# Re-staging of the SSD and RG-LRU side work across the attention pipeline steps on TensorE, ScalarE and VectorE

A Trainium2 kernel in raw Bass, reviewed for correctness before it was run.

## The reference

~~~python
import jax, jax.numpy as jnp
from jax import lax
import numpy as np
D_MODEL = 1024
BATCH = 1
SEQ = 256
DEPTH = 2
D_MIX = D_MODEL
GROUP_W = D_MIX // 4
ROPE_THETA = 500000.0
NORM_EPS = 1e-6
Q_BLOCK = 128
NEG = -1e30
FORCE = 1e4
F32 = jnp.float32
MLA_HEADS = 4
MLA_NOPE = 64
MLA_ROPE = 32
MLA_V = GROUP_W // MLA_HEADS
MLA_Q_RANK = 192
MLA_KV_RANK = 128
NSA_HEADS = 4
NSA_HD = GROUP_W // NSA_HEADS
NSA_ROT = NSA_HD // 4
CMP_STRIDE = 16
CMP_LEN = 2 * CMP_STRIDE
SEL_LEN = 64
SEL_TOPN = 16
WINDOW = 512
LRU_W = GROUP_W
LRU_BLOCKS = 4
LRU_BW = LRU_W // LRU_BLOCKS
LRU_C = 8.0
CONV_W = 4
SSD_HEADS = 4
SSD_HD = GROUP_W // SSD_HEADS
SSD_GROUPS = 2
SSD_STATE = 128
SSD_CHUNK = 128
SSD_DI = SSD_HEADS * SSD_HD
SSD_XBC = SSD_DI + 2 * SSD_GROUPS * SSD_STATE
MLA_COLS = MLA_Q_RANK + MLA_KV_RANK + MLA_ROPE
NSA_COLS = NSA_HEADS * NSA_HD + 6 * NSA_HD + 3 * NSA_HEADS
LRU_COLS = 2 * LRU_W
SSD_COLS = SSD_DI + SSD_XBC + SSD_HEADS
IN_COLS = MLA_COLS + NSA_COLS + LRU_COLS + SSD_COLS
D_FF = 3584
N_EXPERTS = 8
TOP_K = 2
N_DENSE = (DEPTH + 1) // 2
N_MOE = DEPTH // 2
kernel_name = 'hybrid_mla_nsa_rglru_ssd_moe'
def rms_norm(x, g):
    xf = x.astype(F32)
    y = xf * lax.rsqrt(jnp.mean(xf * xf, axis=-1, keepdims=True) + NORM_EPS)
    return (y * g.astype(F32)).astype(x.dtype)
def rope_tables(positions, rot_dim):
    inv = ROPE_THETA ** (-jnp.arange(0, rot_dim, 2, dtype=F32) / rot_dim)
    ang = positions.astype(F32)[:, None] * inv[None, :]
    return jnp.cos(ang), jnp.sin(ang)
def apply_rope(x, cos, sin, rot_dim):
    half = rot_dim // 2
    xf = x.astype(F32)
    x1, x2, xp = xf[..., :half], xf[..., half:rot_dim], xf[..., rot_dim:]
    c, s = cos[None, :, None, :], sin[None, :, None, :]
    return jnp.concatenate([x1 * c - x2 * s, x2 * c + x1 * s, xp], axis=-1).astype(x.dtype)
def causal_dwconv(x, w, b):
    K, C = w.shape
    y = lax.conv_general_dilated(x, w[:, None, :].astype(x.dtype), window_strides=(1,),
                                 padding=[(K - 1, 0)], dimension_numbers=('NWC', 'WIO', 'NWC'),
                                 feature_group_count=C)
    return y + b.astype(x.dtype)
def swiglu(h, wg, wu, wd):
    return (jax.nn.silu(h @ wg) * (h @ wu)) @ wd
def causal_attention_blocks(q, k, v, scale):
    B, S, H, Dk = q.shape
    nb = S // Q_BLOCK
    qb = q.reshape(B, nb, Q_BLOCK, H, Dk).transpose(1, 0, 2, 3, 4)
    kf, vf = k.astype(F32), v.astype(F32)
    kpos = jnp.arange(S)
    def one(args):
        i, qi = args
        s = jnp.einsum('bqhd,bkhd->bhqk', qi.astype(F32), kf) * scale
        qpos = i * Q_BLOCK + jnp.arange(Q_BLOCK)
        s = jnp.where(kpos[None, :] <= qpos[:, None], s, NEG)
        p = jax.nn.softmax(s, axis=-1)
        return jnp.einsum('bhqk,bkhd->bqhd', p, vf)
    o = lax.map(one, (jnp.arange(nb), qb))
    return o.transpose(1, 0, 2, 3, 4).reshape(B, S, H, v.shape[-1])
def mla_mixer(u, cos, sin, q_norm, w_uq, kv_norm, w_ukv):
    B, S, _ = u.shape
    c_q = u[..., :MLA_Q_RANK]
    c_kv = u[..., MLA_Q_RANK:MLA_Q_RANK + MLA_KV_RANK]
    k_pe = u[..., MLA_Q_RANK + MLA_KV_RANK:][:, :, None, :]
    q = (rms_norm(c_q, q_norm) @ w_uq).reshape(B, S, MLA_HEADS, MLA_NOPE + MLA_ROPE)
    kv = (rms_norm(c_kv, kv_norm) @ w_ukv).reshape(B, S, MLA_HEADS, MLA_NOPE + MLA_V)
    q = jnp.concatenate([q[..., :MLA_NOPE], apply_rope(q[..., MLA_NOPE:], cos, sin, MLA_ROPE)], axis=-1)
    k_pe = jnp.broadcast_to(apply_rope(k_pe, cos, sin, MLA_ROPE), (B, S, MLA_HEADS, MLA_ROPE))
    k = jnp.concatenate([kv[..., :MLA_NOPE], k_pe.astype(kv.dtype)], axis=-1)
    v = kv[..., MLA_NOPE:]
    o = causal_attention_blocks(q, k, v, (MLA_NOPE + MLA_ROPE) ** -0.5)
    return o.reshape(B, S, MLA_HEADS * MLA_V)
def nsa_mixer(u, cos, sin, cmp_pe, w_cmp):
    B, S, _ = u.shape
    H, d = NSA_HEADS, NSA_HD
    q = apply_rope(u[..., :H * d].reshape(B, S, H, d), cos, sin, NSA_ROT)
    kvs = u[..., H * d:H * d + 6 * d].reshape(B, S, 6, d)
    gates = jax.nn.sigmoid(u[..., H * d + 6 * d:].astype(F32)).reshape(B, S, H, 3)
    keys = apply_rope(kvs[:, :, 0::2], cos, sin, NSA_ROT)
    vals = kvs[:, :, 1::2]
    scale = d ** -0.5
    nc = S // CMP_STRIDE - 1
    def compress(t, pe, w):
        ch = t.reshape(B, S // CMP_STRIDE, CMP_STRIDE, d)
        blk = jnp.concatenate([ch[:, :-1], ch[:, 1:]], axis=2)
        return ((blk + pe).reshape(B, nc, CMP_LEN * d) @ w).astype(F32)
    kc = compress(keys[:, :, 0], cmp_pe[0], w_cmp[0])
    vc = compress(vals[:, :, 0], cmp_pe[1], w_cmp[1])
    cmp_start = jnp.arange(nc) * CMP_STRIDE
    cmp_last = cmp_start + CMP_LEN - 1
    n_sel = S // SEL_LEN
    n_top = min(SEL_TOPN, n_sel)
    ks_blk = keys[:, :, 1].astype(F32).reshape(B, n_sel, SEL_LEN, d)
    vs_blk = vals[:, :, 1].astype(F32).reshape(B, n_sel, SEL_LEN, d)
    sel_start = jnp.arange(n_sel) * SEL_LEN
    overlap = ((cmp_start[:, None] <= sel_start[None, :] + SEL_LEN - 1)
               & (cmp_last[:, None] >= sel_start[None, :])).astype(F32)
    kw_pad = jnp.pad(keys[:, :, 2].astype(F32), ((0, 0), (WINDOW, 0), (0, 0)))
    vw_pad = jnp.pad(vals[:, :, 2].astype(F32), ((0, 0), (WINDOW, 0), (0, 0)))
    nb = S // Q_BLOCK
    qb = q.reshape(B, nb, Q_BLOCK, H, d).transpose(1, 0, 2, 3, 4)
    gb = gates.reshape(B, nb, Q_BLOCK, H, 3).transpose(1, 0, 2, 3, 4)
    jj = jnp.arange(n_sel)
    woff = jnp.arange(WINDOW + Q_BLOCK)
    def one(args):
        i, qi, gi = args
        qf = qi.astype(F32)
        qpos = i * Q_BLOCK + jnp.arange(Q_BLOCK)
        m_c = cmp_last[None, :] <= qpos[:, None]
        s_c = jnp.einsum('bqhd,bnd->bhqn', qf, kc) * scale
        p_c = jax.nn.softmax(jnp.where(m_c, s_c, NEG), axis=-1) * m_c
        o_c = jnp.einsum('bhqn,bnd->bqhd', p_c, vc)
        imp = jnp.einsum('bhqn,nj->bqj', p_c, overlap)
        cur = qpos // SEL_LEN
        forced = (jj[None, :] == 0) | (jj[None, :] == cur[:, None]) | (jj[None, :] == cur[:, None] - 1)
        imp = jnp.where(jj[None, :] <= cur[:, None], imp + FORCE * forced, NEG)
        top_v, idx = lax.top_k(imp, n_top)
        ok = top_v > 0.5 * NEG
        ksg = jax.vmap(lambda kb, ix: kb[ix])(ks_blk, idx)
        vsg = jax.vmap(lambda vb, ix: vb[ix])(vs_blk, idx)
        tok = idx[..., None] * SEL_LEN + jnp.arange(SEL_LEN)
        m_s = (tok <= qpos[None, :, None, None]) & ok[..., None]
        s_s = jnp.einsum('bqhd,bqnkd->bhqnk', qf, ksg) * scale
        s_s = jnp.where(m_s[:, None], s_s, NEG)
        p_s = jax.nn.softmax(s_s.reshape(B, H, Q_BLOCK, -1), axis=-1).reshape(s_s.shape)
        o_s = jnp.einsum('bhqnk,bqnkd->bqhd', p_s, vsg)
        kwi = lax.dynamic_slice_in_dim(kw_pad, i * Q_BLOCK, WINDOW + Q_BLOCK, axis=1)
        vwi = lax.dynamic_slice_in_dim(vw_pad, i * Q_BLOCK, WINDOW + Q_BLOCK, axis=1)
        kpos = i * Q_BLOCK - WINDOW + woff
        m_w = ((kpos[None, :] <= qpos[:, None]) & (kpos[None, :] > qpos[:, None] - WINDOW)
               & (kpos[None, :] >= 0))
        s_w = jnp.einsum('bqhd,bkd->bhqk', qf, kwi) * scale
        p_w = jax.nn.softmax(jnp.where(m_w, s_w, NEG), axis=-1)
        o_w = jnp.einsum('bhqk,bkd->bqhd', p_w, vwi)
        return gi[..., 0:1] * o_c + gi[..., 1:2] * o_s + gi[..., 2:3] * o_w
    o = lax.map(one, (jnp.arange(nb), qb, gb))
    return o.transpose(1, 0, 2, 3, 4).reshape(B, S, H * d)
def rglru_mixer(u, conv_w, conv_b, w_gate, b_gate, lam):
    B, S, _ = u.shape
    xb = causal_dwconv(u[..., :LRU_W], conv_w, conv_b).astype(F32)
    gbr = u[..., LRU_W:].astype(F32)
    xblk = xb.reshape(B, S, LRU_BLOCKS, LRU_BW)
    g = jnp.einsum('bsnc,gncd->gbsnd', xblk, w_gate.astype(F32)).reshape(2, B, S, LRU_W)
    g = g + b_gate.astype(F32)[:, None, None, :]
    r, i_g = jax.nn.sigmoid(g[0]), jax.nn.sigmoid(g[1])
    log_a = -LRU_C * r * jax.nn.softplus(-lam.astype(F32))
    a = jnp.exp(log_a)
    b = jnp.sqrt(jnp.maximum(-jnp.expm1(2.0 * log_a), 0.0)) * (i_g * xb)
    def comb(e1, e2):
        a1, b1 = e1
        a2, b2 = e2
        return a1 * a2, a2 * b1 + b2
    _, h = lax.associative_scan(comb, (a, b), axis=1)
    return h * jax.nn.gelu(gbr)
def segsum(x):
    T = x.shape[-1]
    xx = jnp.broadcast_to(x[..., None], x.shape + (T,))
    xx = jnp.where(jnp.tril(jnp.ones((T, T), bool), -1), xx, 0.0)
    cs = jnp.cumsum(xx, axis=-2)
    return jnp.where(jnp.tril(jnp.ones((T, T), bool), 0), cs, -jnp.inf)
def ssd_chunked(xdt, dA, Bm, Cm):
    B, S, H, P = xdt.shape
    N = Bm.shape[-1]
    L = SSD_CHUNK
    c = S // L
    x = xdt.reshape(B, c, L, H, P)
    Bc = Bm.reshape(B, c, L, H, N)
    Cc = Cm.reshape(B, c, L, H, N)
    a = dA.reshape(B, c, L, H).transpose(0, 3, 1, 2)
    a_cs = jnp.cumsum(a, axis=-1)
    Lm = jnp.exp(segsum(a))
    scores = jnp.einsum('bclhn,bcshn->bhcls', Cc, Bc) * Lm
    y_diag = jnp.einsum('bhcls,bcshp->bclhp', scores, x)
    decay_states = jnp.exp(a_cs[..., -1:] - a_cs)
    states = jnp.einsum('bclhn,bhcl,bclhp->bchpn', Bc, decay_states, x)
    states = jnp.concatenate([jnp.zeros_like(states[:, :1]), states], axis=1)
    decay_chunk = jnp.exp(segsum(jnp.pad(a_cs[..., -1], ((0, 0), (0, 0), (1, 0)))))
    states = jnp.einsum('bhzc,bchpn->bzhpn', decay_chunk, states)[:, :-1]
    y_off = jnp.einsum('bclhn,bchpn,bhcl->bclhp', Cc, states, jnp.exp(a_cs))
    return (y_diag + y_off).reshape(B, S, H, P)
def ssd_mixer(u, conv_w, conv_b, dt_bias, a_log, d_skip, norm_g):
    B, S, _ = u.shape
    z = u[..., :SSD_DI].astype(F32)
    xbc = jax.nn.silu(causal_dwconv(u[..., SSD_DI:SSD_DI + SSD_XBC], conv_w, conv_b).astype(F32))
    dt = u[..., SSD_DI + SSD_XBC:].astype(F32)
    gn = SSD_GROUPS * SSD_STATE
    xs = xbc[..., :SSD_DI].reshape(B, S, SSD_HEADS, SSD_HD)
    rep = SSD_HEADS // SSD_GROUPS
    Bm = jnp.repeat(xbc[..., SSD_DI:SSD_DI + gn].reshape(B, S, SSD_GROUPS, SSD_STATE), rep, axis=2)
    Cm = jnp.repeat(xbc[..., SSD_DI + gn:].reshape(B, S, SSD_GROUPS, SSD_STATE), rep, axis=2)
    dt = jax.nn.softplus(dt + dt_bias.astype(F32))
    A = -jnp.exp(a_log.astype(F32))
    y = ssd_chunked(xs * dt[..., None], dt * A, Bm, Cm)
    y = y + xs * d_skip.astype(F32)[:, None]
    y = y.reshape(B, S, SSD_DI) * jax.nn.silu(z)
    return rms_norm(y, norm_g)
def moe_ffn(h, router, w_gate, w_up, w_down):
    B, S, D = h.shape
    t = h.reshape(B * S, D)
    logits = (t @ router).astype(F32)
    top_v, idx = lax.top_k(logits, TOP_K)
    wts = jax.nn.softmax(top_v, axis=-1)
    gate = jnp.sum(jax.nn.one_hot(idx, N_EXPERTS, dtype=F32) * wts[..., None], axis=1)
    out = jnp.zeros((B * S, D), F32)
    for e in range(N_EXPERTS):
        out = out + gate[:, e:e + 1] * swiglu(t, w_gate[e], w_up[e], w_down[e]).astype(F32)
    return out.reshape(B, S, D)
def setup_inputs(seed: int = 0) -> dict:
    key = jax.random.key(seed)
    ks = iter(jax.random.split(key, 40))
    nrm = lambda shape, scale: jax.random.normal(next(ks), shape, F32) * scale
    gain = lambda shape: 1.0 + 0.02 * jax.random.normal(next(ks), shape, F32)
    L = DEPTH
    u_a = jax.random.uniform(next(ks), (L, LRU_W), F32, 0.9, 0.999)
    s_a = u_a ** (1.0 / LRU_C)
    dt0 = jnp.exp(jax.random.uniform(next(ks), (L, SSD_HEADS), F32, np.log(1e-3), np.log(1e-1)))
    return {
        'x': jax.random.normal(next(ks), (BATCH, SEQ, D_MODEL), F32),
        'positions': jnp.arange(SEQ, dtype=jnp.int32),
        'norm_mix': gain((L, D_MODEL)),
        'w_in': nrm((L, D_MODEL, IN_COLS), D_MODEL ** -0.5),
        'mla_q_norm': gain((L, MLA_Q_RANK)),
        'mla_w_uq': nrm((L, MLA_Q_RANK, MLA_HEADS * (MLA_NOPE + MLA_ROPE)), MLA_Q_RANK ** -0.5),
        'mla_kv_norm': gain((L, MLA_KV_RANK)),
        'mla_w_ukv': nrm((L, MLA_KV_RANK, MLA_HEADS * (MLA_NOPE + MLA_V)), MLA_KV_RANK ** -0.5),
        'nsa_cmp_pe': nrm((L, 2, CMP_LEN, NSA_HD), 0.02),
        'nsa_w_cmp': nrm((L, 2, CMP_LEN * NSA_HD, NSA_HD), (CMP_LEN * NSA_HD) ** -0.5),
        'lru_conv_w': nrm((L, CONV_W, LRU_W), CONV_W ** -0.5),
        'lru_conv_b': nrm((L, LRU_W), 0.01),
        'lru_w_gate': nrm((L, 2, LRU_BLOCKS, LRU_BW, LRU_BW), LRU_BW ** -0.5),
        'lru_b_gate': nrm((L, 2, LRU_W), 0.01),
        'lru_lambda': jnp.log(s_a / (1.0 - s_a)),
        'ssd_conv_w': nrm((L, CONV_W, SSD_XBC), CONV_W ** -0.5),
        'ssd_conv_b': nrm((L, SSD_XBC), 0.01),
        'ssd_dt_bias': dt0 + jnp.log(-jnp.expm1(-dt0)),
        'ssd_a_log': jnp.log(jax.random.uniform(next(ks), (L, SSD_HEADS), F32, 1.0, 16.0)),
        'ssd_d': gain((L, SSD_HEADS)),
        'group_norm': gain((L, 4, GROUP_W)),
        'w_out': nrm((L, D_MIX, D_MODEL), D_MIX ** -0.5),
        'norm_ffn': gain((L, D_MODEL)),
        'ffn_w_gate': nrm((N_DENSE, D_MODEL, D_FF), D_MODEL ** -0.5),
        'ffn_w_up': nrm((N_DENSE, D_MODEL, D_FF), D_MODEL ** -0.5),
        'ffn_w_down': nrm((N_DENSE, D_FF, D_MODEL), D_FF ** -0.5),
        'moe_router': nrm((N_MOE, D_MODEL, N_EXPERTS), D_MODEL ** -0.5),
        'moe_w_gate': nrm((N_MOE, N_EXPERTS, D_MODEL, D_FF), D_MODEL ** -0.5),
        'moe_w_up': nrm((N_MOE, N_EXPERTS, D_MODEL, D_FF), D_MODEL ** -0.5),
        'moe_w_down': nrm((N_MOE, N_EXPERTS, D_FF, D_MODEL), D_FF ** -0.5),
        'norm_final': gain((D_MODEL,)),
    }
def reference(x, positions, norm_mix, w_in, mla_q_norm, mla_w_uq, mla_kv_norm, mla_w_ukv,
              nsa_cmp_pe, nsa_w_cmp, lru_conv_w, lru_conv_b, lru_w_gate, lru_b_gate, lru_lambda,
              ssd_conv_w, ssd_conv_b, ssd_dt_bias, ssd_a_log, ssd_d, group_norm, w_out, norm_ffn,
              ffn_w_gate, ffn_w_up, ffn_w_down, moe_router, moe_w_gate, moe_w_up, moe_w_down,
              norm_final):
    cos_m, sin_m = rope_tables(positions, MLA_ROPE)
    cos_n, sin_n = rope_tables(positions, NSA_ROT)
    o1 = MLA_COLS
    o2 = o1 + NSA_COLS
    o3 = o2 + LRU_COLS
    h_res = x
    for l in range(DEPTH):
        h = rms_norm(h_res, norm_mix[l])
        u = h @ w_in[l]
        y_a = mla_mixer(u[..., :o1], cos_m, sin_m, mla_q_norm[l], mla_w_uq[l], mla_kv_norm[l], mla_w_ukv[l])
        y_b = nsa_mixer(u[..., o1:o2], cos_n, sin_n, nsa_cmp_pe[l], nsa_w_cmp[l])
        y_c = rglru_mixer(u[..., o2:o3], lru_conv_w[l], lru_conv_b[l], lru_w_gate[l], lru_b_gate[l], lru_lambda[l])
        y_d = ssd_mixer(u[..., o3:], ssd_conv_w[l], ssd_conv_b[l], ssd_dt_bias[l], ssd_a_log[l], ssd_d[l],
                        group_norm[l, 3])
        g = group_norm[l]
        y = jnp.concatenate([rms_norm(y_a, g[0]), rms_norm(y_b, g[1]), rms_norm(y_c, g[2]), y_d], axis=-1)
        h_res = h_res + y @ w_out[l]
        h = rms_norm(h_res, norm_ffn[l])
        if l % 2 == 0:
            f = swiglu(h, ffn_w_gate[l // 2], ffn_w_up[l // 2], ffn_w_down[l // 2])
        else:
            f = moe_ffn(h, moe_router[l // 2], moe_w_gate[l // 2], moe_w_up[l // 2], moe_w_down[l // 2])
        h_res = h_res + f
    return rms_norm(h_res, norm_final).astype(x.dtype)
_drawn_inputs = setup_inputs
def setup_inputs(seed=0):
    import zlib
    import numpy as np
    out = dict(_drawn_inputs(seed))
    spreads = {}
    factors = {'mla_q_norm': 3.422,
     'lru_b_gate': 8.0,
     'ssd_conv_b': 4.398,
     'ssd_d': 3.514,
     'norm_final': 2.942}
    for name, (base, spread) in spreads.items():
        noise = np.random.default_rng([zlib.crc32(name.encode()), seed]).standard_normal(out[name].shape)
        drawn = base * np.exp(spread * noise) if base else spread * noise
        out[name] = __import__('jax').numpy.asarray(drawn.astype(out[name].dtype))
    for name, factor in factors.items():
        out[name] = (out[name] * factor).astype(out[name].dtype)
    return out
~~~

## The kernel before

This version passed the check below.

Parts that the change does not touch are left out, as marked.

~~~python
from contextlib import ExitStack
import numpy as np
import concourse.bass as bass
from concourse import mybir
F32 = mybir.dt.float32
F32R = mybir.dt.float32r
I32 = mybir.dt.int32
U32 = mybir.dt.uint32
ALU = mybir.AluOpType
ACT = mybir.ActivationFunctionType
AX = mybir.AxisListType
P = 128
ROPE_THETA = 500000.0
EPS = 1e-6
NEG = -1e30
MLA_H, NOPE, ROPE, QR, KVR = 4, 64, 32, 192, 128
QK = NOPE + ROPE
HD, NROT, NH = 64, 16, 4
CSTRIDE, CLEN = 16, 32
SSD_H, SSD_G = 4, 2
GW = 256
RING = 7
SLOT = 2048
FC = 512
SPLIT = 3
W_OUT_ORDER = (2, 3, 0, 1)
def trunk(nc, x, positions, norm_mix, w_in, mla_q_norm, mla_w_uq, mla_kv_norm, mla_w_ukv, nsa_cmp_pe,
# ... lines 28 to 30 left out
    D = x.shape[2]
    S = x.shape[1]
    L = norm_mix.shape[0]
    TB = S // P
    KT = D // P
    FF = ffn_w_gate.shape[2]
    NCH = FF // FC
    FT = FC // P
    NE = moe_w_gate.shape[1]
    NC = S // CSTRIDE - 1
    O_NSA = QR + KVR + ROPE
    O_LRU = O_NSA + NH * HD + 6 * HD + 3 * NH
    O_SSD = O_LRU + 2 * GW
    O_XBC = O_SSD + GW
    O_DT = O_XBC + 3 * GW
    IN = O_DT + SSD_H
    assert L == 2 and TB == 2 and KT == 8 and FF % FC == 0 and w_in.shape[2] == IN
    assert S // 64 <= 16 and S <= 512
    UA = 512
    UB = O_LRU - UA
    UT = O_LRU + SSD_H
    MIX_SLOTS, FFN_SLOTS = 14, 6 * NCH
    assert MIX_SLOTS % RING == 0 and FFN_SLOTS % RING == 0
    BASE_MIX = [0, MIX_SLOTS + FFN_SLOTS]
    BASE_FFN = [MIX_SLOTS, 2 * MIX_SLOTS + FFN_SLOTS]
    JOBS = NE + 3
    JT = JOBS + 1
    ctx = ExitStack()
    with ctx:
        def sb(name, shape, dt=F32):
            return ctx.enter_context(nc.sbuf_tensor(name, shape, dt))
        def sem(name):
            return ctx.enter_context(nc.semaphore(name))
# ... lines 64 to 102 left out
        WORK = 24832
# ... lines 104 to 188 left out
        lth = hn[:, 0, :].rearrange("p (i t) -> p i t", i=4)
        lt1, lt2 = (hn[:, 1, i * 2 * S:(i + 1) * 2 * S].rearrange("p (i t) -> p i t", i=2) for i in range(2))
        lrstd = lt2[:, 0, :]
        la, ld, lb, lgate = (hT[:, 2 * i:2 * i + 2, :] for i in range(4))
        yT = hT
        used[0] = in_scratch
# ... lines 195 to 221 left out
        banks = [ctx.enter_context(nc.psum_tensor(f"bank{i}", [P, 512], F32)) for i in range(8)]
# ... lines 223 to 238 left out
        lru_conv, ssd_conv = sem("lru_conv"), sem("ssd_conv")
        lru_vec, lru_act, ssd_vec, ssd_act = sem("lru_vec"), sem("lru_act"), sem("ssd_vec"), sem("ssd_act")
        dec_ready = sem("dec_ready")
        hi_ready, lo_ready, units_used = sem("hi_ready"), sem("lo_ready"), sem("units_used")
# ... lines 243 to 259 left out
        N_PROW = 12
        N_MISC = 3 + 2 + 2
# ... lines 262 to 269 left out
        AJ = [(br, tb) for br in ("mla", "sel", "win", "cmp") for tb in range(TB)]
        KV0 = O_NSA + NH * HD
        FFN_ORDER = []
# ... lines 273 to 277 left out
        AT = {key: 2 * i for i, key in enumerate(FFN_ORDER)}
        assert 2 * len(FFN_ORDER) == FFN_SLOTS
        DENSE = NCH * TB
# ... lines 281 to 291 left out
        def _(pe):
# ... lines 293 to 399 left out
            for l in range(L):
# ... lines 401 to 583 left out
                            mm = pe.transpose(b[:, tb * GW + i * P:tb * GW + (i + 1) * P],
                                              xbc[:, i, tb * P:(tb + 1) * P], ident[:, :])
                    give(mm, 0)
                    pe.wait_ge(ssd_vec, 4 * l + 2)
                    b = bank(0)
                    pe.matmul(b[:, 0:SSD_H], upper[:, :], dts[:, 5, 0, :], start=True, stop=True)
                    pe.matmul(b[:, SSD_H:2 * SSD_H], ones[:, :], dts[:, 5, 0, :], start=True, stop=False)
                    give(pe.matmul(b[:, SSD_H:2 * SSD_H], upper[:, :], dts[:, 5, 1, :], start=False, stop=True), 0)
                    for hp in range(2):
                        b = bank(0)
                        for i in range(2):
                            h = 2 * hp + i
                            da = [dts[:, 5, tb, h:h + 1].broadcast_to([P, P]) for tb in range(TB)]
                            pe.matmul(b[:, i * S:i * S + P], da[0], upper[:, :], start=True, stop=True)
                            pe.matmul(b[:, i * S + P:(i + 1) * S], da[0], ones[:, :], start=True, stop=False)
                            mm = pe.matmul(b[:, i * S + P:(i + 1) * S], da[1], upper[:, :], start=False, stop=True)
                        give(mm, 0)
                def ssd_cb():
                    for sb_ in range(TB):
                        b = bank(0)
                        n = S - sb_ * P
                        for g in range(SSD_G):
                            mm = pe.matmul(b[:, g * n:(g + 1) * n], xbc[:, 2 + g, sb_ * P:(sb_ + 1) * P],
                                           xbc[:, 4 + g, sb_ * P:S], start=True, stop=True)
                        give(mm, 0)
                def ssd_products():
                    pe.wait_ge(dec_ready, l + 1)
                    for tb in range(TB):
                        b = bank(0)
                        for h in range(SSD_H):
                            o = b[:, h * HD:(h + 1) * HD]
                            mm = pe.matmul(o, dec0[:, h, tb * P:(tb + 1) * P], xdt[:, 0, h * HD:(h + 1) * HD],
                                           start=True, stop=(tb == 0))
                            if tb == 1:
                                mm = pe.matmul(o, dec1[:, h, :], xdt[:, 1, h * HD:(h + 1) * HD], start=False, stop=True)
                        give(mm, 0)
                def lru_square():
                    pe.wait_ge(lru_act, 5 * l + 4)
                    b = bank(0)
                    for i in range(2):
                        mm = pe.matmul(b[:, 0:S], ones[:, :], lt1[:, i, :], start=(i == 0), stop=(i == 1))
                    give(mm, 0)
                for n in range(len(AJ) + 2):
                    if n < len(AJ):
                        scores(n)
                    if n >= 2:
                        products(n - 2)
                    if 1 <= n <= len(AJ):
                        turn_probs(n - 1)
                    if n == 0:
                        lru_gates()
                    if n == 2:
                        ssd_sums()
                    if n == 3:
                        compressed_keys()
                    if n == 4:
                        ssd_cb()
                    if n == 5:
                        ssd_products()
                    if n == 6:
                        compressed_values()
                    if n == 7:
                        lru_square()
                def turn_output(i):
                    pe.wait_ge(yn_ready, 2 * l + (1 if i == 2 else 2))
                    b = bank(0)
                    for j in range(2):
                        for tb in range(TB):
                            mm = pe.transpose(b[:, (2 * j + tb) * P:(2 * j + tb + 1) * P],
                                              yn[:, i, tb, j * P:(j + 1) * P], ident[:, :])
                    give(mm, 0)
                    mark["yT", l, i] = gave[0]
                def project_output(i):
                    if i == 0:
                        pe.wait_ge(act_took, gave[1])
                    pe.wait_ge(yT_lo_ready, 4 * l + i + 1)
                    last = i == 3
                    order = [(tb, low) for tb in range(TB) for low in (False, True)] if last else \
                        [(tb, low) for low in (False, True) for tb in range(TB)]
                    for tb, low in order:
                        w = parts_of(p, p, i, low).rearrange("p (k n) -> p k n", k=2)
                        for half in range(2):
                            for k in range(2):
                                kk, t = 2 * W_OUT_ORDER[i] + k, slice(tb * P, (tb + 1) * P)
                                mm = products3(banks[4 + 2 * tb + half][:, :], yT_hi[:, kk, t], yT_lo[:, kk, t],
                                               w[:, k, half * 512:(half + 1) * 512], i == 0 and k == 0,
                                               last and k == 1, low)
                        if last and low and tb == 0:
                            mm.then_inc(proj_done, 1)
                    mm.then_inc(units_used, 1)
                turn_output(2)
                project_output(0)
                turn_output(0)
                turn_output(1)
                for i in range(1, 4):
                    project_output(i)
                turn_normed(2 * l + 1)
                pe.wait_ge(act_took, gave[1])
                pe.wait_ge(dve_took, gave[0])
                if l == 0:
                    ffn(TB, BASE_FFN[0], hT_hi, hT_lo, BASE_FFN[0], 0)
                    pe.wait_ge(res_ready, 4)
            pe.wait_ge(misc_in, 16 * N_MISC)
            for tb in range(TB):
                for k in range(KT):
                    mm = pe.matmul(banks[0][:, tb * NE:(tb + 1) * NE], hT[:, k, tb * P:(tb + 1) * P],
                                   router[:, k, :], start=(k == 0), stop=(k == KT - 1))
            mm.then_inc(route_logits, 1)
            pe.wait_ge(sel_ready, 1)
            pe.matmul(banks[1][:, 0:NE], strict[:, :], sel[:, 0, :], start=True, stop=True)
            pe.matmul(banks[1][:, NE:2 * NE], ones[:, :], sel[:, 0, :], start=True, stop=False)
            pe.matmul(banks[1][:, NE:2 * NE], strict[:, :], sel[:, 1, :], start=False, stop=True)
            pe.matmul(banks[1][:, 2 * NE:3 * NE], ones[:, :], sel[:, 0, :], start=True, stop=False)
# ... lines 697 to 917 left out
        def _(act):
# ... lines 919 to 930 left out
            def mean_square(dst_set, i, src, n, to):
                if squares[0]:
                    act.wait_ge(ms_ready, squares[0])
                squares[0] += 1
                act.activation(to, src, ACT.Square, scale=float(n) ** -0.5,
                               accum_out=stat[:, 4 * dst_set + i:4 * dst_set + i + 1]).then_inc(ms_ready, 1)
            act.wait_ge(x_in, 16 * TB)
# ... lines 938 to 984 left out
            for l in range(L):
# ... lines 986 to 1012 left out
                for tb in range(TB):
                    mean_square(5 * l + 1, tb, utok[:, tb, 0:QR], QR, junk[:, 0, 0:QR])
                    mean_square(5 * l + 1, 2 + tb, utok[:, tb, QR:QR + KVR], KVR, junk[:, 1, 0:KVR])
                act.activation(gates[:, :, :], utok[:, :, O_LRU - 3 * NH:O_LRU], ACT.Tanh, scale=0.5)\
                    .then_inc(gate_th, 1)
                split(p + 7)
# ... lines 1019 to 1021 left out
                act.wait_ge(ssd_vec, 4 * l + 1)
                link(act.activation(dts[:, 2, :, :], dts[:, 1, :, :], ACT.Exp, scale=-1.0))
                act.activation(dts[:, 3, :, :], dts[:, 2, :, :], ACT.Ln, bias=1.0).then_inc(ssd_act, 1)
                split(p + 8, 2)
# ... lines 1026 to 1035 left out
                    act.activation(vtok[:, tb, :, :], v[:, :, NOPE:], ACT.Copy).then_inc(act_took, 1)
                for hp in range(2):
                    b = filled()
                    act.activation(nqT[0:HD, 2 * hp:2 * hp + 2, :],
                                   b[0:HD, :].rearrange("p (h t) -> p h t", h=2), ACT.Copy).then_inc(act_took, 1)
                b = filled()
                act.activation(kvcT[:, :], b[:, 0:S], ACT.Copy)
                act.activation(ksT[0:HD, :], b[0:HD, S:2 * S], ACT.Copy).then_inc(act_took, 1)
                b = filled()
                act.activation(kwT[0:HD, :], b[0:HD, 0:S], ACT.Copy).then_inc(act_took, 1)
                for dst in (qT, kT):
                    for hp in range(2):
                        b = filled()
                        act.activation(dst[0:QK, 2 * hp:2 * hp + 2, :],
                                       b[0:QK, :].rearrange("p (h t) -> p h t", h=2), ACT.Copy)\
                            .then_inc(act_took, 1)
                def exps(n):
                    br, tb = AJ[n]
                    nk = NC if br == "cmp" else (tb + 1) * P
                    act.wait_ge(dve_took, mark["scores", l, n])
                    for h in range(4):
                        e = act.activation(prob[:, n % 2, h, 0:nk], prob[:, n % 2, h, 0:nk], ACT.Exp,
                                           scale=-1.0, bias=rmin[:, n, h:h + 1], accum_out=rsum[:, n, h:h + 1])
                    e.then_inc(exp_ready, 1)
                def turned_probs(n):
                    br, tb = AJ[n]
                    if n >= 2:
                        act.wait_ge(*filled_by[0][mark["pv", l, n - 2] - 1])
                    rows = NC if br == "cmp" else P
                    for i in range(1 if br == "cmp" else tb + 1):
                        b = filled()
                        act.activation(probT[0:rows, n % 2, i * 512:(i + 1) * 512], b[0:rows, :], ACT.Copy)\
                            .then_inc(act_took, 1)
                for n in range(len(AJ) + 1):
                    if n < len(AJ):
                        exps(n)
                    if n >= 1:
                        turned_probs(n - 1)
                    if n == 0:
                        if l == 0:
                            act.wait_ge(half_b_ready, 1)
                        for g in range(2):
                            b = filled()
                            for i in range(2):
                                e = act.activation(lth[:, 2 * g + i, :], b[:, i * S:(i + 1) * S], ACT.Tanh, scale=0.5,
                                                   bias=half_b[:, l, 2 * g + i:2 * g + i + 1])
                            e.then_inc(act_took, 1)
                    if n == 1:
                        act.wait_ge(lru_vec, 5 * l + 1)
                        act.activation(lgate[:, :, :], lgate[:, :, :], ACT.Tanh, scale=float(np.sqrt(2 / np.pi)))\
                            .then_inc(lru_act, 1)
                        act.wait_ge(ssd_conv, l + 1)
                        act.activation(xbc[:, :, :], xbc[:, :, :], ACT.Silu)
                        act.activation(zs[:, :, :], zs[:, :, :], ACT.Silu).then_inc(ssd_act, 1)
                    if n == 2:
                        act.wait_ge(lru_vec, 5 * l + 2)
                        act.activation(lt2[:, :, :], la[:, :, :], ACT.Tanh, scale=0.5).then_inc(lru_act, 1)
                    if n == 3:
                        act.wait_ge(ssd_vec, 4 * l + 3)
                        act.activation(dec0[:, :, :], dec0[:, :, :], ACT.Exp)
                        act.activation(dec1[:, :, :], dec1[:, :, :], ACT.Exp).then_inc(ssd_act, 1)
                    if n == 4:
                        act.wait_ge(lru_vec, 5 * l + 3)
                        act.activation(lb[:, :, :], lb[:, :, :], ACT.Sqrt).then_inc(lru_act, 1)
                    if n == 6:
                        act.wait_ge(lru_vec, 5 * l + 4)
                        act.activation(lt1[:, :, :], lgate[:, :, :], ACT.Square, scale=GW ** -0.5).then_inc(lru_act, 1)
                        act.wait_ge(ssd_vec, 4 * l + 4)
                        for tb in range(TB):
                            mean_square(5 * l + 2, tb, yd[:, tb, :], GW, junk[:, 1, :])
                    if n == 8:
                        act.wait_ge(lru_vec, 5 * l + 5)
                        act.activation(lrstd[:, :], lrstd[:, :], ACT.Sqrt).then_inc(lru_act, 1)
                act.wait_ge(o_ready, l + 1)
                for i, o in enumerate((oa, ob)):
                    for tb in range(TB):
                        mean_square(5 * l + 3, 2 * i + tb, o[:, tb, :], GW, junk[:, 0, :])
                for i, q in enumerate(W_OUT_ORDER):
                    if i < 3:
                        split(p + 10 + i)
                    if q == 2:
                        act.wait_ge(yT_ready, l + 1)
                    else:
                        act.wait_ge(dve_took, mark["yT", l, 2 if q == 3 else q])
                    act.activation(yT_hi[:, 2 * q:2 * q + 2, :], yT[:, 2 * q:2 * q + 2, :], ACT.Copy)\
                        .then_inc(yT_hi_ready, 1)
                split(p + 13)
                filled0 = list(fills)
                if l == 0:
                    split(p + 14)
                for tb in range(TB):
                    act.wait_ge(res_ready, 4 * l + tb + 1)
                    mean_square(5 * l + 4, tb, xres[:, tb, :], D, hn[:, tb, :])
                if l == 0:
                    split(p + 15)
                    split_input(1)
                    split(p + 16)
                    ffn(TB, BASE_FFN[0], BASE_FFN[0], 0, 0, filled0, 3)
                    fills[:] = [n + 16 * FFN_SLOTS // RING for n in filled0]
            act.wait_ge(route_diff, 1)
            act.activation(topw[:, 1, :], topw[:, 0, :], ACT.Exp).then_inc(route_exp, 1)
            PER_JOB = 16 * FFN_SLOTS // RING
            def output_by_slot(u0):
                if u0 is not None:
                    act.wait_ge(units_used, u0)
                for half in range(2):
                    act.activation(ysb[:, half * 512:(half + 1) * 512], banks[4 + half][:, :], ACT.Copy)\
                        .then_inc(y_ready, 1)
            def split_tokens(jobs_before, u_read=None):
                act.wait_ge(xg_ready, jobs_before + 1)
                if u_read is not None:
                    act.wait_ge(units_used, u_read)
                act.activation(xT_hi[:, :, :], xg[:, :, :], ACT.Copy).then_inc(xT_hi_ready, 1)
            split_tokens(0)
            act.wait_ge(zero_sums, 1)
            def job(j, u0, s0):
                def more():
                    output_by_slot(u0)
                ffn(1, BASE_FFN[1], u0, s0, j * PER_JOB, fills, 0, more)
# ... lines 1155 to 1164 left out
        def _(dve):
# ... lines 1166 to 1191 left out
            TURN = 2 * np.pi
            MAGIC = 1.5 * 2.0 ** 23
            PARTS = [6.28125, 1.93500518798828125e-3]
# ... lines 1195 to 1300 left out
            for l in range(L):
# ... lines 1302 to 1408 left out
                def score_rows(n):
# ... lines 1410 to 1413 left out
                    per = 4 if br == "cmp" else 512 // nk
                    scale = float(QK if br == "mla" else HD) ** -0.5
                    m = cmbias[:, tb, :] if br == "cmp" else cbias[:, P - tb * P:2 * P]
                    for g in range(4 // per):
                        b = filled()
                        for i in range(per):
                            h = g * per + i
                            ins = dve.tensor_tensor_reduce(prob[:, n % 2, h, 0:nk], b[:, i * nk:(i + 1) * nk], m,
                                                           -scale, -NEG, ALU.add, ALU.min, rmin[:, n, h:h + 1])
                        take_bank(ins)
                def mask_cmp(n):
                    tb = AJ[n][1]
                    dve.wait_ge(exp_ready, 8 * l + n + 1)
                    signal(dve.tensor_tensor(prob[:, n % 2, :, 0:NC], prob[:, n % 2, :, 0:NC],
                                             cmask[:, tb:tb + 1, :].broadcast_to([P, 4, NC]), ALU.mult),
                           "masked", masked)
                def outputs(n):
                    br, tb = AJ[n]
                    dve.wait_ge(exp_ready, 8 * l + n + 1)
                    link(dve.reciprocal(coef[:, n, :], rsum[:, n, :]))
                    if br != "mla":
                        i = ("cmp", "sel", "win").index(br)
                        link(dve.tensor_tensor(coef[:, n, :], coef[:, n, :],
                                               gates[:, tb, i:i + 3 * NH - 2:3], ALU.mult))
                    b = filled()
                    c = coef[:, n, :].unsqueeze(2).broadcast_to([P, 4, HD])
                    dst = {"mla": oa[:, tb, :], "sel": ob[:, tb, :]}.get(br, ot[:, :])
                    take_bank(dve.tensor_tensor(dst.rearrange("p (h d) -> p h d", h=4),
                                                b[:, 0:GW].rearrange("p (h d) -> p h d", h=4), c, ALU.mult))
                    if br in ("win", "cmp"):
                        ins = dve.tensor_tensor(ob[:, tb, :], ob[:, tb, :], ot[:, :], ALU.add)
                        if n == len(AJ) - 1:
                            signal(ins, "o", o_ready)
                        else:
                            link(ins)
                g = lraw[:, 2:4, 3:3 + S]
                for n in range(len(AJ) + 2):
                    if n < len(AJ):
                        score_rows(n)
                    if 1 <= n <= len(AJ) and AJ[n - 1][0] == "cmp":
                        mask_cmp(n - 1)
                    if n >= 2:
                        outputs(n - 2)
                    if n == 0:
                        dve.wait_ge(ssd_act, 3 * l + 1)
                        dve.wait_ge(lam_logs, 3)
                        link(dve.scalar_tensor_tensor(out=dts[:, 4, :, :], in0=dts[:, 0, :, :], scalar=0.0,
                                                      in1=dts[:, 3, :, :], op0=ALU.max, op1=ALU.add))
                        signal(dve.scalar_tensor_tensor(out=dts[:, 5, :, :], in0=dts[:, 4, :, :], scalar=-1.0,
                                                        in1=neg_a[:, l:l + 1, :].broadcast_to([P, TB, SSD_H]),
                                                        op0=ALU.mult, op1=ALU.mult), "ssd_vec", ssd_vec)
                        link(dve.tensor_tensor(lgate[:, :, :], g, g, ALU.mult))
                        link(dve.tensor_scalar(lgate[:, :, :], lgate[:, :, :], 0.044715, 1.0, ALU.mult, ALU.add))
                        signal(dve.tensor_tensor(lgate[:, :, :], lgate[:, :, :], g, ALU.mult), "lru_vec", lru_vec)
                    if n == 1:
                        dve.wait_ge(act_took, mark["lgate", l])
                        for i in range(2):
                            ins = dve.tensor_scalar(la[:, i, :], lth[:, i, :], 1.0, lru_c[:, l, i:i + 1], ALU.add, ALU.mult)
                            if i == 0:
                                link(ins)
                            else:
                                signal(ins, "lru_vec", lru_vec)
                    if n == 2:
                        b = filled()
                        take_bank(dve.tensor_copy(xtok[:, :, :], b[:, :].rearrange("p (t c) -> p t c", t=TB)))
                        for tb in range(TB):
                            link(dve.tensor_tensor(xdt[:, tb, :].rearrange("p (h d) -> p h d", h=SSD_H),
                                                   xtok[:, tb, :].rearrange("p (h d) -> p h d", h=SSD_H),
                                                   dts[:, 4, tb, :].unsqueeze(2).broadcast_to([P, SSD_H, HD]), ALU.mult))
                        b = filled()
                        take_bank(dve.tensor_scalar(nacs[:, :, :], b[:, 0:TB * SSD_H].rearrange("p (t h) -> p t h", t=TB),
                                                    -1.0, None, ALU.mult))
                        for hp in range(2):
                            b = filled()
                            for i in range(2):
                                h = 2 * hp + i
                                link(dve.tensor_scalar(dec0[:, h, :], b[:, i * S:(i + 1) * S], nacs[:, 0, h:h + 1], 0.0,
                                                       ALU.add, ALU.min))
                                ins = dve.tensor_scalar(dec1[:, h, :], b[:, i * S + P:(i + 1) * S], nacs[:, 1, h:h + 1],
                                                        0.0, ALU.add, ALU.min)
                                if i == 0:
                                    link(ins)
                            take_bank(ins)
                        signal(dve.tensor_copy(flag[:, 0:1], ones[:, 0:1]), "ssd_vec", ssd_vec)
                    if n == 3:
                        dve.wait_ge(lru_act, 5 * l + 2)
                        link(dve.tensor_scalar(ld[:, :, :], lt2[:, :, :], -1.0, 1.0, ALU.mult, ALU.add))
                        link(dve.reciprocal(ld[:, :, :], ld[:, :, :]))
                        link(dve.scalar_tensor_tensor(out=lb[:, :, :], in0=lt2[:, :, :], scalar=-4.0, in1=ld[:, :, :],
                                                      op0=ALU.mult, op1=ALU.mult))
                        signal(dve.scalar_tensor_tensor(out=lb[:, :, :], in0=lb[:, :, :], scalar=0.0,
                                                        in1=ld[:, :, :], op0=ALU.max, op1=ALU.mult),
                               "lru_vec", lru_vec)
                        link(dve.scalar_tensor_tensor(out=lt2[:, :, :], in0=lt2[:, :, :], scalar=1.0, in1=ld[:, :, :],
                                                      op0=ALU.add, op1=ALU.mult))
                        link(dve.scalar_tensor_tensor(out=lt1[:, :, :], in0=lth[:, 2:4, :], scalar=1.0, in1=xb[:, :, :],
                                                      op0=ALU.add, op1=ALU.mult))
                        dve.wait_ge(lru_act, 5 * l + 1)
                        link(dve.scalar_tensor_tensor(out=lgate[:, :, :], in0=lgate[:, :, :], scalar=1.0, in1=g,
                                                      op0=ALU.add, op1=ALU.mult))
                    if n == 3:
                        b = filled()
                        take_bank(dve.tensor_copy(kcT[0:HD, :], b[0:HD, 0:NC]))
                        signal(dve.tensor_copy(flag[:, 0:1], ones[:, 0:1]), "cmp", cmp_ready)
                    if n == 6:
                        b = filled()
                        take_bank(dve.tensor_copy(vc[0:NC, :], b[0:NC, 0:HD]))
                        signal(dve.tensor_copy(flag[:, 0:1], ones[:, 0:1]), "cmp", cmp_ready)
                    if n == 4:
                        dve.wait_ge(ssd_act, 3 * l + 3)
                        tri = upper[:, :].unsqueeze(1).broadcast_to([P, SSD_H, P])
                        link(dve.tensor_tensor(dec0[:, :, 0:P], dec0[:, :, 0:P], tri, ALU.mult))
                        link(dve.tensor_tensor(dec1[:, :, :], dec1[:, :, :], tri, ALU.mult))
                        for d, n in ((dec0, S), (dec1, P)):
                            b = filled()
                            for g_ in range(SSD_G):
                                v = d[:, 2 * g_:2 * g_ + 2, :]
                                sc = b[:, g_ * n:(g_ + 1) * n].unsqueeze(1).broadcast_to([P, 2, n])
                                ins = dve.tensor_tensor(v, v, sc, ALU.mult)
                                if g_ == 0:
                                    link(ins)
                            take_bank(ins)
                        signal(dve.tensor_copy(flag[:, 0:1], ones[:, 0:1]), "dec", dec_ready)
                    if n == 5:
                        dve.wait_ge(lru_act, 5 * l + 3)
                        link(dve.scalar_tensor_tensor(out=lb[:, :, :], in0=lb[:, :, :], scalar=0.5, in1=lt1[:, :, :],
                                                      op0=ALU.mult, op1=ALU.mult))
                        for i in range(2):
                            link(dve.tensor_tensor_scan(la[:, i, :], lt2[:, i, :], lb[:, i, :], 0.0, ALU.mult, ALU.add))
                        signal(dve.scalar_tensor_tensor(out=lgate[:, :, :], in0=lgate[:, :, :], scalar=0.5, in1=la[:, :, :],
                                                        op0=ALU.mult, op1=ALU.mult), "lru_vec", lru_vec)
                        for tb in range(TB):
                            link(dve.tensor_tensor(yd[:, tb, :].rearrange("p (h d) -> p h d", h=SSD_H),
                                                   xtok[:, tb, :].rearrange("p (h d) -> p h d", h=SSD_H),
                                                   ssd_par[:, l, 2, :].unsqueeze(2).broadcast_to([P, SSD_H, HD]), ALU.mult))
                        for tb in range(TB):
                            b = filled()
                            take_bank(dve.tensor_tensor(yd[:, tb, :], yd[:, tb, :], b[:, 0:GW], ALU.add))
                        signal(dve.tensor_tensor(yd[:, :, :], yd[:, :, :], zs[:, :, :], ALU.mult), "ssd_vec", ssd_vec)
                    if n == 7:
                        b = filled()
                        take_bank(dve.tensor_scalar(lrstd[:, :], b[:, 0:S], EPS, None, ALU.add))
                        signal(dve.tensor_copy(flag[:, 0:1], ones[:, 0:1]), "lru_vec", lru_vec)
                    if n == 9:
                        dve.wait_ge(lru_act, 5 * l + 5)
                        link(dve.reciprocal(lrstd[:, :], lrstd[:, :]))
                        for i in range(2):
                            ins = dve.scalar_tensor_tensor(out=yT[:, 4 + i, :], in0=lgate[:, i, :],
                                                           scalar=pcol(l, "grp", 4 + i), in1=lrstd[:, :],
                                                           op0=ALU.mult, op1=ALU.mult)
                            if i == 0:
                                link(ins)
                            else:
                                signal(ins, "yT", yT_ready)
                dve.wait_ge(rstd_ready, 7 * l + 4)
                r0 = 4 * (5 * l + 2)
                for tb in range(TB):
                    ins = dve.tensor_scalar(yn[:, 2, tb, :], yd[:, tb, :], rstd[:, r0 + tb:r0 + tb + 1], None,
                                            ALU.mult)
                    if tb == 0:
                        link(ins)
                    else:
                        signal(ins, "yn", yn_ready)
                def turned_output(grp):
                    b = filled()
                    gain = par[:, l, PR["grp"] + 2 * grp:PR["grp"] + 2 * grp + 2].unsqueeze(2)\
                        .broadcast_to([P, 2, S])
                    take_bank(dve.tensor_tensor(yT[:, 2 * grp:2 * grp + 2, :],
                                                b[:, :].rearrange("p (k t) -> p k t", k=2), gain, ALU.mult))
                def split_output(i):
                    dve.wait_ge(yT_hi_ready, 4 * l + i + 1)
                    q = W_OUT_ORDER[i]
                    dve.tensor_tensor(yT_lo[:, 2 * q:2 * q + 2, :], yT[:, 2 * q:2 * q + 2, :],
                                      yT_hi[:, 2 * q:2 * q + 2, :].bitcast(F32), ALU.subtract)\
                        .then_inc(yT_lo_ready, 1)
                split_output(0)
                split(p + 10)
                turned_output(3)
                dve.wait_ge(rstd_ready, 7 * l + 5)
                r0 = 4 * (5 * l + 3)
                for i, o in enumerate((oa, ob)):
                    for tb in range(TB):
                        ins = dve.tensor_scalar(yn[:, i, tb, :], o[:, tb, :],
# ... lines 1597 to 1726 left out
_INS = ['x', 'positions', 'norm_mix', 'w_in', 'mla_q_norm', 'mla_w_uq', 'mla_kv_norm', 'mla_w_ukv', 'nsa_cmp_pe',
# ... lines 1728 to 1730 left out
def kernel(**inputs):
# ... lines 1732 to 1735 left out
    for name in _INS:
        a = np.ascontiguousarray(inputs[name])
        arrays[f"in_{name}_dram"] = a
        args.append(nc.dram_tensor(f"in_{name}_dram", a.shape, mybir.dt.from_np(a.dtype), kind="ExternalInput").ap())
    out = nc.dram_tensor("out_dram", inputs["x"].shape, F32, kind="ExternalOutput").ap()
# ... lines 1741 to 1744 left out
~~~

## The change

The mixer hides the SSD and RG-LRU branches inside the steps of a software-pipelined attention loop that all three compute engines walk with the same index. The change moves most SSD stages about one step later: the SiLU to step 2, sums and decay preparation to step 3, the exponentials to step 4, decay times scores to step 5, and the products and the skip term to step 6. The LRU stages keep their steps, and its tanh now precedes the SiLU on ScalarE. The aim is to give each handoff a full step of slack so that no engine idles waiting for another.

~~~diff
--- before.py
+++ after.py
@@ -631,18 +631,16 @@
                     if 1 <= n <= len(AJ):
                         turn_probs(n - 1)
                     if n == 0:
                         lru_gates()
-                    if n == 2:
+                    if n == 3:
                         ssd_sums()
-                    if n == 3:
                         compressed_keys()
-                    if n == 4:
+                    if n == 5:
                         ssd_cb()
-                    if n == 5:
-                        ssd_products()
                     if n == 6:
                         compressed_values()
+                        ssd_products()
                     if n == 7:
                         lru_square()
                 def turn_output(i):
                     pe.wait_ge(yn_ready, 2 * l + (1 if i == 2 else 2))
@@ -1083,15 +1081,15 @@
                     if n == 1:
                         act.wait_ge(lru_vec, 5 * l + 1)
                         act.activation(lgate[:, :, :], lgate[:, :, :], ACT.Tanh, scale=float(np.sqrt(2 / np.pi)))\
                             .then_inc(lru_act, 1)
+                    if n == 2:
+                        act.wait_ge(lru_vec, 5 * l + 2)
+                        act.activation(lt2[:, :, :], la[:, :, :], ACT.Tanh, scale=0.5).then_inc(lru_act, 1)
                         act.wait_ge(ssd_conv, l + 1)
                         act.activation(xbc[:, :, :], xbc[:, :, :], ACT.Silu)
                         act.activation(zs[:, :, :], zs[:, :, :], ACT.Silu).then_inc(ssd_act, 1)
-                    if n == 2:
-                        act.wait_ge(lru_vec, 5 * l + 2)
-                        act.activation(lt2[:, :, :], la[:, :, :], ACT.Tanh, scale=0.5).then_inc(lru_act, 1)
-                    if n == 3:
+                    if n == 4:
                         act.wait_ge(ssd_vec, 4 * l + 3)
                         act.activation(dec0[:, :, :], dec0[:, :, :], ACT.Exp)
                         act.activation(dec1[:, :, :], dec1[:, :, :], ACT.Exp).then_inc(ssd_act, 1)
                     if n == 4:
@@ -1099,8 +1097,9 @@
                         act.activation(lb[:, :, :], lb[:, :, :], ACT.Sqrt).then_inc(lru_act, 1)
                     if n == 6:
                         act.wait_ge(lru_vec, 5 * l + 4)
                         act.activation(lt1[:, :, :], lgate[:, :, :], ACT.Square, scale=GW ** -0.5).then_inc(lru_act, 1)
+                    if n == 7:
                         act.wait_ge(ssd_vec, 4 * l + 4)
                         for tb in range(TB):
                             mean_square(5 * l + 2, tb, yd[:, tb, :], GW, junk[:, 1, :])
                     if n == 8:
@@ -1472,9 +1471,9 @@
                             if i == 0:
                                 link(ins)
                             else:
                                 signal(ins, "lru_vec", lru_vec)
-                    if n == 2:
+                    if n == 3:
                         b = filled()
                         take_bank(dve.tensor_copy(xtok[:, :, :], b[:, :].rearrange("p (t c) -> p t c", t=TB)))
                         for tb in range(TB):
                             link(dve.tensor_tensor(xdt[:, tb, :].rearrange("p (h d) -> p h d", h=SSD_H),
@@ -1518,9 +1517,9 @@
                     if n == 6:
                         b = filled()
                         take_bank(dve.tensor_copy(vc[0:NC, :], b[0:NC, 0:HD]))
                         signal(dve.tensor_copy(flag[:, 0:1], ones[:, 0:1]), "cmp", cmp_ready)
-                    if n == 4:
+                    if n == 5:
                         dve.wait_ge(ssd_act, 3 * l + 3)
                         tri = upper[:, :].unsqueeze(1).broadcast_to([P, SSD_H, P])
                         link(dve.tensor_tensor(dec0[:, :, 0:P], dec0[:, :, 0:P], tri, ALU.mult))
                         link(dve.tensor_tensor(dec1[:, :, :], dec1[:, :, :], tri, ALU.mult))
@@ -1541,8 +1540,9 @@
                         for i in range(2):
                             link(dve.tensor_tensor_scan(la[:, i, :], lt2[:, i, :], lb[:, i, :], 0.0, ALU.mult, ALU.add))
                         signal(dve.scalar_tensor_tensor(out=lgate[:, :, :], in0=lgate[:, :, :], scalar=0.5, in1=la[:, :, :],
                                                         op0=ALU.mult, op1=ALU.mult), "lru_vec", lru_vec)
+                    if n == 6:
                         for tb in range(TB):
                             link(dve.tensor_tensor(yd[:, tb, :].rearrange("p (h d) -> p h d", h=SSD_H),
                                                    xtok[:, tb, :].rearrange("p (h d) -> p h d", h=SSD_H),
                                                    ssd_par[:, l, 2, :].unsqueeze(2).broadcast_to([P, SSD_H, HD]), ALU.mult))
~~~

## The check

The check is the build for the chip, then a run in the instruction-level simulator with its race detector on. The run must end, and the outputs must be finite and agree with the reference within bounds. The ways it can end:

A. it passes
B. a data race: two accesses to the same memory (SBUF, PSUM or DRAM) that nothing orders, a PSUM bank conflict among them
C. a semaphore race: a wait that different increments can meet, or an increment or clear that is not ordered with a wait and can change what the wait sees
D. deadlock or hang: instructions wait on each other for ever, whether the build finds the cycle, the simulator stops, or the run times out
E. NaN or inf turns up in an output or on the way
F. wrong values: finite, but they differ from the reference by more than the check allows
G. a read of memory that was never written or still holds another tile's data, or an access out of bounds
H. the build refuses the kernel: no space, an operand or instruction that the hardware rules do not allow, or a check of the builder such as low-precision accumulation
I. the chip stops the program with an error

## The review, before the run

**Bank order, TensorE to VectorE.** `filled()` on VectorE must take banks in the order in which TensorE calls `give(..., 0)`.
- Step 3: TensorE issues `ssd_sums()` (xtok, nacs, two `hp` banks), then `compressed_keys()`. VectorE takes xtok, nacs, two `hp` banks, then `kcT`. These match.
- Step 5: `ssd_cb()` gives two banks, and the `dec0`/`dec1` loop takes two.
- Step 6: `compressed_values()` then `ssd_products()`. VectorE takes `vc`, then two `yd` banks in the new `if n == 6`. These match.
- Step 7: `lru_square()` against `lrstd`. These match.

**ssd_act.** The increments are Ln (1), SiLU at step 2 (2) and the decay Exp at step 4 (3). VectorE's `dve.wait_ge(ssd_act, 3 * l + 3)` moves to step 5, after ScalarE's step 4. Safe.

**ssd_vec.** The fourth increment moves to VectorE step 6. ScalarE waits for `4 * l + 4` at step 7. The third comes from VectorE step 3 and is awaited at ScalarE step 4. Safe.

**dec_ready.** It is signalled at VectorE step 5 and awaited in `ssd_products()` at TensorE step 6. Safe.

**Buffers.** `xdt`, `dec0`, `dec1`, `xtok` and `zs` keep the same producer-to-consumer chains, one step later. `kcT` is still ready at step 3, before the first compressed scores at step 6. `vc` is ready at step 6, before `products(6)` at step 8. Aliases in the omitted scratch layout cannot be checked, which leaves a small risk of a race. Shapes, dtypes and arithmetic do not change.

**Control flow while the VectorE program is emitted (least trusted place).** The decay block contains `for d, n in ((dec0, S), (dec1, P)):`. This rebinds the pipeline index `n`, which leaves the block as `P`, that is 128.
- Before the change the block ran under `if n == 4`. The tests after it are for 5, 7 and 9, so nothing due at step 4 was lost, and the outer `for` reset `n`.
- After the change the block runs under `if n == 5`. The next statement in the same trip is the LRU block, also `if n == 5`, and it now sees 128. It is never emitted, in either layer.

The lost block holds the wait on `lru_act` for `5 * l + 3`, the `lb` product, the two `tensor_tensor_scan` calls, the final `lgate` product and the fourth `lru_vec` signal. The new `if n == 6` for `yd` is unaffected, because it is reached in the next trip with `n` reset.

**lru_vec counted for l = 0.** VectorE increments at step 0 (1), step 1 (2) and step 3 (3). Step 5 should give 4 but emits nothing. The next signal is in step 7, after the `lrstd` bank is taken.
- ScalarE at step 6 finishes `exps(6)` and `turned_probs(5)`, then blocks on `act.wait_ge(lru_vec, 5 * l + 4)` with the value at 3. Its Square would have raised `lru_act` to 4.
- TensorE at step 7 reaches `lru_square()` and blocks on `pe.wait_ge(lru_act, 5 * l + 4)` with the value at 3.
- VectorE at step 7 can finish `score_rows(7)`, `mask_cmp(6)` and `outputs(5)`. It then blocks in `filled()`, waiting for the `lru_square` bank. Only past that point would it raise `lru_vec` to 4.

ScalarE waits for VectorE, VectorE for TensorE, and TensorE for ScalarE. No other visible code increments `lru_vec`, and the `5 * l + k` waits account for exactly five increments per layer. This is the unsatisfiable set of semaphore waits that the Trainium skill's "Debugging Trainium Hangs" page lists among the causes of a kernel-level hang.

The missing scan would also leave wrong LRU values, but the run stops in layer 0 before any output exists. The omitted block uses no bank, so the bank lists stay consistent and the build has no visible reason to object.

Chances: A 2%, B 2%, C 1%, D 92%, E 0.5%, F 1.5%, G 0.5%, H 0.4%, I 0.1%.

Forecast: D

## The result

The version deadlocked.

~~~text
DeadlockException: Deadlock detected!
simulate(): machine quiescent with 20 timeline(s) still parked — deadlock:
  core 0 I-4892: parked on SemWait { wait: SyncWait { sync_type: semaphore, id: 154, ant_name: Some("lo_ready"), wait_mode: sem_ge_imm, wait_value: Some(11), wait_reg: None }, receive_overhead_ns: 0 }
  core 0 I-5805: parked on SemWait { wait: SyncWait { sync_type: semaphore, id: 127, ant_name: Some("ms_ready"), wait_mode: sem_ge_imm, wait_value: Some(8), wait_reg: None }, receive_overhead_ns: 35 }
  core 0 I-5807: parked on DeviceAcquire { device: Engine { engine: Pool, component: WAIT_STAGE }, role: OTHER, parts: DeviceParts { mask: 65535, mode: 0 } }
  core 0 I-5809: parked on DeviceAcquire { device: Engine { engine: Pool, component: WAIT_STAGE }, role: OTHER, parts: DeviceParts { mask: 65535, mode: 0 } }
  core 0 I-5811: parked on DeviceAcquire { device: Engine { engine: Pool, component: WAIT_STAGE }, role: OTHER, parts: DeviceParts { mask: 65535, mode: 0 } }
  core 0 I-5813: parked on DeviceAcquire { device: Engine { engine: Pool, component: WAIT_STAGE }, role: OTHER, parts: DeviceParts { mask: 65535, mode: 0 } }
  core 0 I-6061: parked on SemWait { wait: SyncWait { sync_type: semaphore, id: 148, ant_name: Some("lru_vec"), wait_mode: sem_ge_imm, wait_value: Some(4), wait_reg: None }, receive_overhead_ns: 8 }
  core 0 I-6063: parked on DeviceAcquire { device: Engine { engine: Activation, component: WAIT_STAGE }, role: OTHER, parts: DeviceParts { mask: 65535, mode: 0 } }
  core 0 I-6064: parked on DeviceAcquire { device: Engine { engine: Activation, component: WAIT_STAGE }, role: OTHER, parts: DeviceParts { mask: 65535, mode: 0 } }
  core 0 I-6065: parked on DeviceAcquire { device: Engine { engine: Activation, component: WAIT_STAGE }, role: OTHER, parts: DeviceParts { mask: 65535, mode: 0 } }
  core 0 I-6066: parked on DeviceAcquire { device: Engine { engine: Activation, component: WAIT_STAGE }, role: OTHER, parts: DeviceParts { mask: 65535, mode: 0 } }
  core 0 I-6068: parked on DeviceAcquire { device: Engine { engine: Activation, component: WAIT_STAGE }, role: OTHER, parts: DeviceParts { mask: 65535, mode: 0 } }
  core 0 I-7605: parked on SemWait { wait: SyncWait { sync_type: semaphore, id: 118, ant_name: Some("for_dve"), wait_mode: sem_ge_imm, wait_value: Some(41), wait_reg: None }, receive_overhead_ns: 7 }
  core 0 I-7607: parked on DeviceAcquire { device: Engine { engine: DVE, component: WAIT_STAGE }, role: OTHER, parts: DeviceParts { mask: 65535, mode: 0 } }
[cut]
~~~

## The repair

A later version passed the same check. Against the failing version:

~~~diff
--- before.py
+++ after.py
@@ -1517,23 +1517,23 @@
                     if n == 6:
                         b = filled()
                         take_bank(dve.tensor_copy(vc[0:NC, :], b[0:NC, 0:HD]))
                         signal(dve.tensor_copy(flag[:, 0:1], ones[:, 0:1]), "cmp", cmp_ready)
                     if n == 5:
                         dve.wait_ge(ssd_act, 3 * l + 3)
                         tri = upper[:, :].unsqueeze(1).broadcast_to([P, SSD_H, P])
                         link(dve.tensor_tensor(dec0[:, :, 0:P], dec0[:, :, 0:P], tri, ALU.mult))
                         link(dve.tensor_tensor(dec1[:, :, :], dec1[:, :, :], tri, ALU.mult))
-                        for d, n in ((dec0, S), (dec1, P)):
+                        for d, w in ((dec0, S), (dec1, P)):
                             b = filled()
                             for g_ in range(SSD_G):
                                 v = d[:, 2 * g_:2 * g_ + 2, :]
-                                sc = b[:, g_ * n:(g_ + 1) * n].unsqueeze(1).broadcast_to([P, 2, n])
+                                sc = b[:, g_ * w:(g_ + 1) * w].unsqueeze(1).broadcast_to([P, 2, w])
                                 ins = dve.tensor_tensor(v, v, sc, ALU.mult)
                                 if g_ == 0:
                                     link(ins)
                             take_bank(ins)
                         signal(dve.tensor_copy(flag[:, 0:1], ones[:, 0:1]), "dec", dec_ready)
                     if n == 5:
                         dve.wait_ge(lru_act, 5 * l + 3)
                         link(dve.scalar_tensor_tensor(out=lb[:, :, :], in0=lb[:, :, :], scalar=0.5, in1=lt1[:, :, :],
                                                       op0=ALU.mult, op1=ALU.mult))
~~~

## Which parts matter

Each of these was run through the same check:

- only the part of the repair at lines 1526 to 1526 (from `for d, n in ((dec0, S), (dec1, P)):`) of the failing version: was refused by the build ("AssertionError: tensor_tensor free size mismatch: AP[0] has 512 elements per partition, AP[2] has 10 elements per partition /   line 1741, in kernel: trunk(nc, *args, out) /   line 1163, in trunk: @block.vector")

## Why

The fault is a name collision in the Python that emits the VectorE program. The decay block contains `for d, n in ((dec0, S), (dec1, P)):`, inside the pipeline loop `for n in range(len(AJ) + 2):`. When that inner loop ends, `n` is `P`, which is 128, for the rest of the trip.

In the version before, the block stood under `if n == 4`. The tests below it were for 5, 7 and 9, so nothing due in trip 4 was skipped, and the outer loop reset `n`. The change moved the block to `if n == 5`. The LRU block just below it is also `if n == 5`, now compares 128 with 5, and is not emitted in either layer.

The lost block held the wait for `lru_act` at `5 * l + 3`, the `lb` product, both `tensor_tensor_scan` calls and the final `lgate` product. That last product carried the fourth `lru_vec` signal of the layer.

The three engines in code order, for layer 0:
- VectorE signals `lru_vec` in trips 0, 1 and 3, giving 3. Trip 5 should give 4 and emits nothing. The next signal is in trip 7, behind `b = filled()` and `take_bank(...)` for `lrstd`.
- ScalarE in trip 6 has `act.wait_ge(lru_vec, 5 * l + 4)`, then the Square that raises `lru_act` to 4.
- TensorE in trip 7 has `pe.wait_ge(lru_act, 5 * l + 4)` in `lru_square()`, then the matmuls and the `give(mm, 0)` that fills the bank for VectorE.

So ScalarE waits for VectorE, VectorE for the bank from TensorE, and TensorE for ScalarE. The tool shows the ScalarE side exactly: I-6061 is parked on `lru_vec` with value 4, with Activation instructions queued behind it. I-7605 is parked on `for_dve` at 41, with a DVE instruction behind it, which fits `filled()` on VectorE.

I-5805 is parked on `ms_ready` at 8, with Pool instructions behind it. Its increments come from `mean_square`, and the two `yd` calls now stand in ScalarE's trip 7, beyond the blocked wait. It therefore looks like a consequence.

The repair renames the inner variable to `w` in the `for` line and in the three uses in the `sc` line. `n` stays 5, the LRU block is emitted and the fourth signal exists. That is a cure: the missing instructions, the scans included, are back. The re-staging itself is untouched and the repaired version passed, so moving the stages was not wrong in itself.

Both changed lines are needed. With only the `for` line changed, `sc` still reads `n`, now the trip index. The build then refused with 512 against 10 elements. The view `v` has 2 × 256 = 512, and `sc` broadcast to `[P, 2, 5]` has 10. That run also confirms that the index is 5 at this point. No line of the repair is unrelated.

The evidence leaves some things open. The message is cut, so TensorE's park on `lru_act` is not visible. The `for_dve` value of 41 cannot be counted in full, because earlier banks are in omitted lines. The wait on `lo_ready` at 11 cannot be placed.

## On a chip

The same program should hang on a chip: the signalling instruction is absent from what is built, so the three engines' waits cannot be met whatever the timing. The Trainium skill's page "Debugging Trainium Hangs" names an unsatisfiable set of semaphore waits as a cause of kernel-level hangs; no chip run is shown.

## The review in hindsight

The review was right in cause and letter. The deciding step was to look at how the VectorE program is emitted as well as at semaphore counts: "This rebinds the pipeline index `n`, which leaves the block as `P`, that is 128." It then compared the tests below the block before and after the move, which explains why the old version passed with the same loop in it.

The count of `lru_vec` that followed predicted a ScalarE wait for 4, and the tool printed that wait. The partial repair, with its 10-element operand, confirms that the index is 5 there.

Two statements go further than the evidence: TensorE is said to reach `lru_square()` and block on `lru_act`, and VectorE to be waiting for the `lru_square` bank in particular. The bank bookkeeping is in omitted lines and the printed message is cut, so those exact stopping places are plausible but not shown.

## What to carry to other kernels

When a block is moved to another trip of a loop unrolled in Python, look for inner loops in it that reuse the outer index, and read every test on that index further down the same trip. A rebinding that was harmless under one step number can silently drop a later block with the same number. After such a move, count each semaphore's emitted increments per layer against its waits, starting from the code that really gets emitted. When renaming the inner variable, change all its uses together: renaming only the loop header was refused by the build here.
